# A change to a kernel

A Trainium2 kernel in Tile for eight cores. Each change is traced through the code before it is run; then its result is given, and at the end why.

## The inputs

From the reference program:

~~~python
D_MODEL = 2048
BATCH = 1
SEQ = 512
DEPTH = 2
MIX_WIDTH = 2048
CONV_WIDTH = 1024
CONV_KERNEL = 31
MOBA_HEADS = 8
MOBA_HEAD_DIM = 128
MOBA_WIDTH = MOBA_HEADS * MOBA_HEAD_DIM
MOBA_BLOCK = 256
MOBA_TOPK = 3
MOBA_QCHUNK = 32
EVEN_IN = 3 * CONV_WIDTH + 4 * MOBA_WIDTH
DSA_HEADS = 16
DSA_HEAD_DIM = 128
DSA_WIDTH = DSA_HEADS * DSA_HEAD_DIM
Q_LORA = 512
KV_LORA = 256
IDX_HEADS = 16
IDX_DIM = 64
DSA_TOPK_MAX = 256
DSA_QCHUNK = 128
ODD_IN = Q_LORA + KV_LORA + IDX_DIM + IDX_HEADS + DSA_WIDTH
N_EVEN = (DEPTH + 1) // 2
N_ODD = DEPTH // 2
EPS = 1e-6
kernel_name = 'hybrid_conformer_moba_dsa_block'
_drawn_inputs = setup_float32
def setup_float32(seed: int = 0) -> dict:
    key = jax.random.key(0)
    ks = jax.random.split(key, 24)
    f32 = jnp.float32
    out_mult = (2.0 * DEPTH) ** -0.5
    def w(k, shape, fan_in, mult=1.0):
        return jax.random.normal(k, shape, f32) * (mult * fan_in ** -0.5)
    def gain(k, shape):
        return 1.0 + 0.02 * jax.random.normal(k, shape, f32)
    def bias(k, shape):
        return 0.02 * jax.random.normal(k, shape, f32)
    return {
        'x': jax.random.normal(ks[0], (BATCH, SEQ, D_MODEL), f32),
        'even_norm': gain(ks[1], (N_EVEN, D_MODEL)),
        'even_w_in': w(ks[2], (N_EVEN, D_MODEL, EVEN_IN), D_MODEL),
        'even_b_glu': bias(ks[3], (N_EVEN, 2 * CONV_WIDTH)),
        'even_w_dw': w(ks[4], (N_EVEN, CONV_KERNEL, CONV_WIDTH), CONV_KERNEL),
        'even_b_dw': bias(ks[5], (N_EVEN, CONV_WIDTH)),
        'even_conv_ln_g': gain(ks[6], (N_EVEN, CONV_WIDTH)),
        'even_conv_ln_b': bias(ks[7], (N_EVEN, CONV_WIDTH)),
        'even_w_pw': w(ks[8], (N_EVEN, CONV_WIDTH, CONV_WIDTH), CONV_WIDTH),
        'even_b_pw': bias(ks[9], (N_EVEN, CONV_WIDTH)),
        'even_w_out': w(ks[10], (N_EVEN, MIX_WIDTH, D_MODEL), MIX_WIDTH, out_mult),
        'odd_norm': gain(ks[11], (N_ODD, D_MODEL)),
        'odd_w_in': w(ks[12], (N_ODD, D_MODEL, ODD_IN), D_MODEL),
        'odd_q_norm': gain(ks[13], (N_ODD, Q_LORA)),
        'odd_w_qb': w(ks[14], (N_ODD, Q_LORA, DSA_WIDTH), Q_LORA),
        'odd_kv_norm': gain(ks[15], (N_ODD, KV_LORA)),
        'odd_w_uk': w(ks[16], (N_ODD, DSA_HEADS, DSA_HEAD_DIM, KV_LORA), DSA_HEAD_DIM),
        'odd_w_uv': w(ks[17], (N_ODD, DSA_HEADS, KV_LORA, DSA_HEAD_DIM), KV_LORA),
        'odd_w_iq': w(ks[18], (N_ODD, Q_LORA, IDX_HEADS * IDX_DIM), Q_LORA),
        'odd_ik_ln_g': gain(ks[19], (N_ODD, IDX_DIM)),
        'odd_ik_ln_b': bias(ks[20], (N_ODD, IDX_DIM)),
        'odd_w_out': w(ks[21], (N_ODD, DSA_WIDTH, D_MODEL), DSA_WIDTH, out_mult),
        'final_norm': gain(ks[22], (D_MODEL,)),
    }
def setup_float32(seed=0):
    import zlib
    import numpy as np
    out = dict(_drawn_inputs(seed))
    spreads = {}
    factors = {'even_norm': 8.0,
     'even_b_glu': 8.0,
     'even_b_dw': 8.0,
     'even_conv_ln_g': 8.0,
     'even_conv_ln_b': 8.0,
     'even_b_pw': 8.0,
     'odd_norm': 6.607,
     'odd_q_norm': 8.0,
     'odd_kv_norm': 8.0,
     'odd_ik_ln_g': 8.0,
     'odd_ik_ln_b': 8.0,
     'final_norm': 2.824}
    for name, (base, spread) in spreads.items():
        noise = np.random.default_rng([zlib.crc32(name.encode()), seed]).standard_normal(out[name].shape)
        drawn = base * np.exp(spread * noise) if base else spread * noise
        out[name] = jnp.asarray(drawn.astype(out[name].dtype))
    for name, factor in factors.items():
        out[name] = (out[name] * factor).astype(out[name].dtype)
    return out
def setup_inputs():
    return {k: jnp.asarray(v).astype(jnp.bfloat16) for k, v in setup_float32(0).items()}
~~~

## The kernel

This version passes the check below. Parts that the changes do not touch are left out, as marked.

~~~python
from contextlib import ExitStack
from concourse import bass, mybir
from concourse.kernels.custom_comms.mesh import tile_mesh_alltoall_device
from concourse.libnrt import PhysicalAddress, logical_to_physical_core_id
from concourse.replica_groups import get_dma_mask_from_physical
F32 = mybir.dt.float32
BF = mybir.dt.bfloat16
F16 = mybir.dt.float16
I32 = mybir.dt.int32
AF = mybir.ActivationFunctionType
OP = mybir.AluOpType
AX = mybir.AxisListType
G8 = [list(range(8))]
T, D, P = 512, 2048, 128
EPS = 1e-6
NEG = -1.0e30
TOPK = 128
NI = 4
SC = 128.0 ** -0.5
def input_shard_spec():
    return {}
def kernel(tc, ins, outs):
    nc = tc.nc
    out = outs[0]
    x = ins["x"]
    w1 = ins["even_w_in"]
    w2 = ins["odd_w_in"]
    pid = nc.partition_id()
    ds = bass.ds
    def own(n, base=0):
        return ds(pid * n + base, n)
    with ExitStack() as st:
        sb = st.enter_context(tc.sbuf_pool(name="sb", bufs=1))
        wk = st.enter_context(tc.sbuf_pool(name="wk", bufs=2))
        ps = st.enter_context(tc.psum_pool(name="ps", bufs=4))
        pt = st.enter_context(tc.psum_pool(name="pt", bufs=2))
        st.enter_context(tc.manual_schedule(engines={mybir.EngineType.PE}))
        def acc():
            return ps.tile([P, 512], F32, name="acc", tag="acc")
        def small(shape, dt=F32):
            return pt.tile(shape, dt, name="sm", tag="sm")
        def tpb(shape, dt=BF):
            return pt.tile(shape, dt, name="tp", tag="tp")
        def tmp(tag, shape=None, dt=F32):
            return wk.tile(shape or [P, 512], dt, name="t" + tag, tag=tag)
        streams = iter(range(64))
        def allgather(d, s, pat):
            with tc.collective(replica_groups=G8, shared_outs=[d], sems=1, stream="x%d" % next(streams)) as cc:
                (sem,) = cc.sems
                inc = cc.remote_dma_broadcast_einops(d, s, remote_sem=sem, repeat=pat)
                cc.wait_inc(sem, inc, acquire=[d])
        def gather0(d, s):
            with tc.collective(replica_groups=G8, shared_outs=[d], sems=1, stream="x%d" % next(streams)) as cc:
                (sem,) = cc.sems
                for arm in tc.SwitchCoreId([mybir.EngineType.Pool], n=128):
                    rank = arm.logical % 8
                    phys = [logical_to_physical_core_id(arm.logical - rank + i, arm.node_id_4) for i in range(8)]
                    masks = [get_dma_mask_from_physical(p, phys[0]) for p in phys]
                    if rank == 0:
                        cc.wait_entry_barrier(synchronizes=[d])
                        cc.wait_inc(sem, sum(bin(m).count("1") for m in masks[1:]), acquire=[d])
                    else:
                        root = PhysicalAddress.from_phys(phys[0], node_id=arm.node_id_4)
                        cc.remote_dma(d[:, rank - 1, :], s, remote_sem=sem, pid=root.pnc, routing_id=root.rid,
                                      dma_engine_mask=masks[rank])
        def a2a(d, s):
            tile_mesh_alltoall_device(tc, d, s, replica_groups=G8, stream="x%d" % next(streams))
        wz = sb.tile([P, P], BF, name="wz")
        nc.vector.memset(wz[:], 0.0)
        wza = sb.tile([P, 1], F32, name="wza")
        nc.scalar.activation(wza[:], wz[:, 0:1], AF.Tanh)
        wzp = tpb([P, P], F32)
        for _ in range(27):
            nc.tensor.matmul(wzp[:], lhsT=wz[:], rhs=wz[:], start=True, stop=True)
        idf = sb.tile([P, P], F32, name="idf")
        nc.gpsimd.memset(idf[:], 0.0)
        nc.gpsimd.affine_select(out=idf[:], in_=idf[:], compare_op=OP.not_equal, fill=1.0, base=0,
                                pattern=[[-1, P]], channel_multiplier=1)
        idb = sb.tile([P, P], BF, name="idb")
        nc.vector.tensor_copy(idb[:], idf[:])
        vga = sb.tile([16, P], BF, name="vga")
        nc.sync.dma_start(out=vga[:], in_=ins["even_norm"][0, :].rearrange("(k p) -> k p", p=P))
        vec = sb.tile([P, P], BF, name="vec")
        nc.vector.memset(vec[:], 0.0)
        vcv = sb.tile([P, P], BF, name="vcv")
        nc.vector.memset(vcv[:], 0.0)
        xr = sb.tile([P, 4, 4, 512], BF, name="xr", tag="A")
        wa = sb.tile([P, 16, 2, P], BF, name="wa", tag="E")
        for c0, n in ((0, 256), (256, 256), (512, 512), (1024, 512), (1536, 512)):
            c = c0 // 512
            nc.sync.dma_start(out=xr[:, c, :, c0 % 512:c0 % 512 + n],
                              in_=x[0, :, c0:c0 + n].rearrange("(t p) f -> p t f", p=P))
            for j in range(2):
                nc.sync.dma_start(out=wa[:, c0 // P:(c0 + n) // P, j, :],
                                  in_=w1[0, c0:c0 + n, own(P, j * 1024)].rearrange("(k p) f -> p k f", p=P))
        GO, QN, KN, LG, LB, BP, IG, IB = 0, 16, 20, 22, 30, 38, 46, 47
        DW, B0, B1, BD = 0, 31, 32, 33
        def vrow(name, c0, n):
            nc.gpsimd.dma_start(out=vec[c0:c0 + n, :], in_=ins[name][0, :].rearrange("(k p) -> k p", p=P))
        nc.gpsimd.dma_start(out=vcv[B0:B0 + 1, :], in_=ins["even_b_glu"][0:1, own(P)])
        nc.gpsimd.dma_start(out=vcv[B1:B1 + 1, :], in_=ins["even_b_glu"][0:1, own(P, 1024)])
        nc.gpsimd.dma_start(out=vcv[DW:DW + 31, :], in_=ins["even_w_dw"][0, :, own(P)])
        nc.gpsimd.dma_start(out=vcv[BD:BD + 1, :], in_=ins["even_b_dw"][0:1, own(P)])
        vrow("even_conv_ln_g", LG, 8)
        vrow("even_conv_ln_b", LB, 8)
        vrow("even_b_pw", BP, 8)
        vrow("odd_norm", GO, 16)
        vrow("odd_q_norm", QN, 4)
        vrow("odd_kv_norm", KN, 2)
        nc.gpsimd.dma_start(out=vec[IG:IG + 1, 0:64], in_=ins["odd_ik_ln_g"][0:1, :])
        nc.gpsimd.dma_start(out=vec[IB:IB + 1, 0:64], in_=ins["odd_ik_ln_b"][0:1, :])
        wr = sb.tile([P, 5, 16, P], BF, name="wr", tag="B")
        for j, base in enumerate((5120, 4096, 3072, 6144, 2048)):
            nc.sync.dma_start(out=wr[:, j, :, :],
                              in_=w1[0, :, own(P, base)].rearrange("(k p) f -> p k f", p=P))
        xown = sb.tile([64, 2048], BF, name="xown", tag="XO")
        nc.sync.dma_start(out=xown[:], in_=x[0, own(64), :])
        wpw = sb.tile([P, 8, 1024], BF, name="wpw", tag="A")
        nc.sync.dma_start(out=wpw[:], in_=ins["even_w_pw"][0, :, :].rearrange("(k p) f -> p k f", p=P))
        wo = {}
        def wo_load(tag, k0, n, behind=None):
            w_ = sb.tile([P, n, 2048], BF, name="wo" + tag, tag=tag)
            if behind is not None:
                nc.gpsimd.tensor_copy(w_[0:1, 0, 0:1], behind)
            nc.sync.dma_start(out=w_[:], in_=ins["even_w_out"][0, k0 * P:(k0 + n) * P, :].rearrange("(k p) f -> p k f", p=P))
            for i in range(n):
                wo[k0 + i] = w_[:, i, :]
        wo_load("W0", 8, 4)
        wo_load("W1", 12, 4)
        idh = sb.tile([P, P], F16, name="idh")
        nc.vector.tensor_copy(idh[:], idf[:])
        nidb = sb.tile([P, P], BF, name="nidb")
        nc.vector.tensor_scalar(nidb[:], idf[:], NEG, None, OP.mult)
        onesf = sb.tile([P, P], F32, name="onesf")
        nc.vector.memset(onesf[:], 1.0)
        nhalf = sb.tile([P, 8], F32, name="nhalf")
        nc.vector.memset(nhalf[:], -0.5)
        cau = sb.tile([P, P], BF, name="cau")
        nc.gpsimd.memset(cau[:], 0.0)
        nc.gpsimd.affine_select(out=cau[:], in_=cau[:], compare_op=OP.is_ge, fill=1.0, base=0,
                                pattern=[[1, P]], channel_multiplier=-1)
        band = sb.tile([64, 960], F32, name="band", tag="PT")
        nc.gpsimd.memset(band[:], 0.0)
        nc.gpsimd.affine_select(out=band[:], in_=band[:], compare_op=OP.is_ge, fill=NEG, base=448,
                                pattern=[[-1, 960]], channel_multiplier=1)
        cb = sb.tile([P, 512], F32, name="cb")
        nc.gpsimd.memset(cb[64:128, :], 0.0)
        nc.gpsimd.tensor_copy(cb[0:64, :], band[:, ds(448 - pid * 64, 512)])
        steps = sb.tile([P, NI, 6], F32, name="steps")
        sgn = sb.tile([P, 5], F32, name="sgn")
        for i in range(NI):
            w = 5.0 ** -(i + 1)
            for h in range(2):
                hs = slice(64 * h, 64 * h + 64)
                nc.gpsimd.memset(steps[hs, i, 0:1], (1 + h) * w)
                nc.gpsimd.memset(steps[hs, i, 1:2], -(3 + h) * w)
            nc.gpsimd.memset(steps[:, i, 2:3], 0.0)
            nc.gpsimd.memset(steps[:, i, 3:4], w)
            nc.gpsimd.memset(steps[:, i, 4:5], -w)
            nc.gpsimd.memset(steps[:, i, 5:6], w * (1.0 - 2.0 ** -18))
        for i, v_ in enumerate((1.0, -1.0, 1.0, float(TOPK), float(2 * TOPK - T))):
            nc.gpsimd.memset(sgn[:, i:i + 1], v_)
        id2 = sb.tile([P, 64], F32, name="id2")
        nc.gpsimd.tensor_copy(id2[0:64, :], idf[0:64, 0:64])
        nc.gpsimd.tensor_copy(id2[64:128, :], idf[64:128, 64:128])
        iota8 = sb.tile([64, 8], F32, name="iota8")
        for i in range(8):
            nc.gpsimd.memset(iota8[:, i:i + 1], float(i))
        gap_ = tpb([P, 16])
        nc.tensor.transpose(gap_[:], vga[:], idb[0:16, 0:16])
        vg = sb.tile([P, 16], F32, name="vg")
        nc.vector.tensor_copy(vg[:], gap_[:])
        def bcast(v4, dst_ps, nt=4, np=P):
            for t in range(nt):
                nc.tensor.matmul(dst_ps[:, t * np:(t + 1) * np], lhsT=v4[:, t:t + 1].broadcast_to([np, P]),
                                 rhs=idf[0:np, 0:np], start=True, stop=True)
        def rsqrt(dst, src, n, np=P):
            nc.gpsimd.tensor_tensor(dst, src, nhalf[0:np, 0:n], OP.pow)
        def split(hi, lo, src):
            nc.scalar.copy(hi, src)
            nc.vector.tensor_tensor(lo, src, hi, OP.subtract)
        xh = sb.tile([P, 16, 512], BF, name="xh", tag="C")
        xl = sb.tile([P, 16, 512], BF, name="xl", tag="D")
        sq = sb.tile([P, 4, 4], F32, name="sq")
        one = sb.tile([P, 4], F32, name="one")
        sqat = (2, 4, 6, 9)
        av, ag = acc(), acc()
        tps = {}
        def x_t(k):
            tps[k] = tp = (tpb if k % 2 else small)([P, 512], BF)
            for t in range(4):
                nc.tensor.transpose(tp[:, t * P:(t + 1) * P], xr[:, k // 4, t, k % 4 * P:(k % 4 + 1) * P], idb[:])
        def x_m(k):
            tp = tps.pop(k)
            nc.scalar.activation(xh[:, k, :], tp[:], AF.Copy, scale=vg[:, k:k + 1])
            nc.vector.scalar_tensor_tensor(xl[:, k, :], tp[:], vg[:, k:k + 1], xh[:, k, :], OP.mult, OP.subtract)
            if k in sqat:
                b_ = sqat.index(k)
                nc.vector.tensor_tensor(one[:, b_:b_ + 1], xh[:, k, 0:1], xh[:, k, 0:1], OP.is_equal)
                for t in range(4):
                    junk = tmp("junk", [P, 512], BF)
                    if t % 2:
                        nc.scalar.activation(junk[:], xr[:, b_, t, :], AF.Square, scale=one[:, b_:b_ + 1],
                                             accum_out=sq[:, t, b_:b_ + 1])
                    else:
                        nc.vector.scalar_tensor_tensor(junk[:], xr[:, b_, t, :], one[:, b_:b_ + 1], xr[:, b_, t, :],
                                                       OP.mult, OP.mult, accum_out=sq[:, t, b_:b_ + 1])
            for j, a in enumerate((av, ag)):
                nc.tensor.matmul(a[:], lhsT=wa[:, k, j, :], rhs=xh[:, k, :], start=(k == 0), stop=False)
# ... lines 210 to 219 left out
        ms = sb.tile([P, 4], F32, name="ms")
        nc.vector.tensor_reduce(ms[:], sq[:], AX.X, OP.add)
        nc.vector.tensor_scalar(ms[:], ms[:], 1.0 / D, EPS, OP.mult, OP.add)
        rs1 = sb.tile([P, 4], F32, name="rs1")
        rsqrt(rs1[:], ms[:], 4)
        rsh = sb.tile([P, 2, 4], BF, name="rsh")
# ... lines 226 to 228 left out
        def proj(j, a=None, k0=0, k1=16):
            a = acc() if a is None else a
            for k in range(k0, k1):
                nc.tensor.matmul(a[:], lhsT=wr[:, j, k, :], rhs=xh[:, k, :], start=(k == 0), stop=False)
                nc.tensor.matmul(a[:], lhsT=wr[:, j, k, :], rhs=xl[:, k, :], start=False, stop=(k == 15))
            return a
# ... lines 235 to 240 left out
        r1 = sb.tile([P, 512], F32, name="r1", tag="R")
# ... lines 242 to 244 left out
        vc = sb.tile([P, P], F32, name="vc")
        nc.vector.tensor_copy(vc[:], vcp[:])
        def ccol(i):
            return vc[:, i:i + 1]
        hb1 = sb.tile([P, 1], F32, name="hb1")
        nc.vector.tensor_scalar(hb1[:], ccol(B1), 0.5, None, OP.mult)
        dwh = sb.tile([P, 31], F32, name="dwh")
        nc.vector.tensor_scalar(dwh[:], vc[:, DW:DW + 31], 0.5, None, OP.mult)
        u = sb.tile([P, 542], F32, name="u", tag="U")
# ... lines 254 to 263 left out
        vT = sb.tile([P, 512], F32, name="vT", tag="vT")
        nc.vector.tensor_tensor(vT[:], pv[:], r1[:], OP.mult)
        pk = proj(1)
        kT = sb.tile([P, 512], F32, name="kT", tag="kT")
        nc.vector.tensor_tensor(kT[:], pk[:], r1[:], OP.mult)
        y = sb.tile([P, 512], F32, name="y", tag="Y")
        yb_ = sb.tile([P, 512], F32, name="yb_", tag="gat")
# ... lines 271 to 279 left out
        yt = sb.tile([P, 8, 64], F32, name="yt", tag="yt")
# ... lines 281 to 284 left out
        wqb = sb.tile([P, 4, 256], BF, name="wqb")
        nc.sync.dma_start(out=wqb[:], in_=ins["odd_w_qb"][0, :, own(256)].rearrange("(k p) f -> p k f", p=P))
        wuk = sb.tile([P, 2, 256], BF, name="wuk")
        nc.sync.dma_start(out=wuk[:], in_=ins["odd_w_uk"][0, own(2), :, :].rearrange("h d c -> d h c"))
        wuv = sb.tile([P, 2, 2, P], BF, name="wuv")
        nc.sync.dma_start(out=wuv[:].rearrange("p h c d -> p (h c) d"),
                          in_=ins["odd_w_uv"][0, own(2), :, :].rearrange("h (c p) d -> p (h c) d", p=P))
        fnb = sb.tile([P, 256], BF, name="fnb")
        nc.sync.dma_start(out=fnb[:], in_=ins["final_norm"][own(256)].unsqueeze(0).broadcast_to([P, 256]))
        pq = proj(2)
        qT = sb.tile([P, 512], F32, name="qT", tag="qT")
# ... lines 296 to 299 left out
        vn = sb.tile([P, 4, P], F32, name="vn", tag="vn")
# ... lines 301 to 303 left out
        vt = sb.tile([P, P], F32, name="vt")
        nc.vector.tensor_copy(vt[:], vp[:])
        def col(i, n=P):
            return vt[0:n, i:i + 1]
        def vb(c0, n, w=64):
            return vt[:, c0:c0 + n].unsqueeze(2).broadcast_to([P, n, w])
        bph = sb.tile([P, 8], F32, name="bph")
        nc.vector.tensor_scalar(bph[:], vt[:, BP:BP + 8], 0.5, None, OP.mult)
        def gate2(a, r, dst):
            z = tmp("f32a")
            nc.vector.tensor_tensor(z[:], a[:], r, OP.mult)
            t_ = tmp("f32b")
            nc.scalar.activation(t_[:], z[:], AF.Tanh, scale=0.5)
            nc.vector.scalar_tensor_tensor(dst, t_[:], 1.0, z[:], OP.add, OP.mult)
        pbg = proj(3, None, 0, 2)
        pes = []
        for t in range(4):
            s = acc()
            w = (t + 1) * P
            nc.tensor.matmul(s[:, 0:w], lhsT=qT[:, t * P:(t + 1) * P], rhs=kT[:, 0:w], start=True, stop=False,
                             skip_group_check=True)
            nc.tensor.matmul(s[:, t * P:w], lhsT=cau[:], rhs=nidb[:], start=False, stop=True, skip_group_check=True)
            mx = wk.tile([P, 1], F32, name="mx", tag="mx")
            nc.vector.tensor_reduce(mx[:], s[:, 0:w], AX.X, OP.max, negate=True)
            pe = sb.tile([P, w], F32, name="pe%d" % t, tag=("pe0", "yas", "pe2", "ybr")[t])
            sm = wk.tile([P, 1], F32, name="smm", tag="smm")
            nc.scalar.activation(pe[:], s[:, 0:w], AF.Exp, bias=mx[:], accum_out=sm[:])
            nc.vector.reciprocal(sm[:], sm[:])
            nc.vector.tensor_scalar(pe[:], pe[:], sm[:], None, OP.mult)
            pes.append(pe)
        pbg = proj(3, pbg, 2, 11)
        with tc.high_priority(offset=150):
            yt2 = tmp("f32b", [P, 8, 64])
            nc.scalar.activation(yt2[:], yt[:], AF.Square)
            yr = sb.tile([P, 2, 64], F32, name="yr")
            for i, s_ in enumerate((yt, yt2)):
                nc.vector.tensor_reduce(yr[:, i, :], s_[:].rearrange("p r q -> p q r"), AX.X, OP.add)
            ys = small([64, 2])
            for i in range(2):
                nc.tensor.matmul(ys[:, i:i + 1], lhsT=yr[:, i, :], rhs=onesf[:, 0:1], start=True, stop=True)
            mu = sb.tile([64, 2], F32, name="mu")
            nc.vector.tensor_scalar(mu[:], ys[:], 1.0 / 1024, None, OP.mult)
            va = sb.tile([64, 2], F32, name="va")
# ... lines 347 to 349 left out
            cf1 = sb.tile([64, 2], F32, name="cf1")
# ... lines 351 to 353 left out
        with tc.high_priority(offset=150):
# ... lines 355 to 364 left out
            hh = sb.tile([P, 8, 2, 64], BF, name="hh", tag="hh")
            split(hh[:, :, 0, :], hh[:, :, 1, :], hf[:])
        PT = sb.tile([P, 4, 512], F32, name="PT", tag="PT")
        for t in range(4):
            tp = (small if t % 2 else tpb)([P, 4, P], F32)
            for kt in range(t + 1):
                nc.tensor.transpose(tp[:, kt, :], pes[t][:, kt * P:(kt + 1) * P], idf[:])
            nc.scalar.copy(PT[:, 0:t + 1, t * P:(t + 1) * P], tp[:, 0:t + 1, :])
        gb = sb.tile([P, 512], F32, name="gb", tag="g0")
        gate2(pbg, r1[:], gb[:])
        pag = proj(4)
        ga = sb.tile([P, 512], F32, name="ga", tag="g1")
        gate2(pag, r1[:], ga[:])
        gat = sb.tile([P, 8, 64], F32, name="gat", tag="gat")
        a2a(gat[:], ga[:].rearrange("p (s q) -> p s q", s=8))
        w2a = sb.tile([P, 8, 848], BF, name="w2a", tag="C")
        w2b = sb.tile([P, 8, 848], BF, name="w2b", tag="D")
        wlt = sb.tile([P, 10240], BF, name="wlt", tag="B")
# ... lines 383 to 397 left out
        ybs = sb.tile([P, 8, 2, 64], BF, name="ybs", tag="ybs")
        split(ybs[:, :, 0, :], ybs[:, :, 1, :], yf[:].rearrange("p (s q) -> p s q", s=8))
        ybr = sb.tile([P, 8, 2, 64], BF, name="ybr", tag="ybr")
# ... lines 401 to 410 left out
        yas = sb.tile([P, 8, 2, 64], BF, name="yas", tag="yas")
# ... lines 412 to 419 left out
        x2 = sb.tile([64, 2048], F32, name="x2", tag="PT")
        ssx = sb.tile([64, 4], F32, name="ssx")
        xx = sb.tile([64, 2, 8, 2, 256], BF, name="xx", tag="W0")
        xhs = sb.tile([P, 16, 64], BF, name="xhs", tag="yt")
        xall = sb.tile([P, 2, 8, 8, 64], BF, name="xall", tag="W1")
        def x2_m(c):
            for r in range(8):
                nc.tensor.matmul(xa[c][:], lhsT=yas[:, r, :, :].rearrange("p h q -> p (h q)"),
                                 rhs=wo[r][:, c * 512:(c + 1) * 512], start=False, stop=(r == 7))
        def x2_e(c):
            cs = slice(c * 512, (c + 1) * 512)
            lo_ = tmp("f32b", [64, 512])
            nc.scalar.copy(lo_[:], xa[c][64:128, :])
            nc.vector.tensor_tensor(x2[:, cs], xa[c][0:64, :], lo_[:], OP.add)
        xgs = {}
        def x2_t(c):
            xp = (small if c % 2 else tpb)([P, 4, 64], F32)
            for k in range(4):
                nc.tensor.transpose(xp[:, k, :], x2[:, (4 * c + k) * P:(4 * c + k + 1) * P], idf[0:64, 0:64])
            xgs[c] = xg = tmp("f32a", [P, 4, 64])
            nc.vector.tensor_tensor(xg[:], xp[:], vb(GO + 4 * c, 4), OP.mult)
        def x2_s(c):
            ks = slice(4 * c, 4 * c + 4)
            split(xo[:, ks, 0, :], xo[:, ks, 1, :], xgs[c][:])
            nc.scalar.copy(xhs[:, ks, :], xgs[c][:])
            if c % 2:
                g = c // 2
                allgather(xall[:, g, :, :, :].rearrange("p r k q -> p r (k q)"),
                          xhs[:, 8 * g:8 * g + 8, :].rearrange("p k q -> p (k q)"), "R p f -> S p R f")
        def x2_o(c):
            cs = slice(c * 512, (c + 1) * 512)
            junk = tmp("junk", [P, 512], BF)
            nc.scalar.activation(junk[0:64, :], x2[:, cs], AF.Square, accum_out=ssx[:, c:c + 1])
            xv = x2[:, cs].rearrange("q (s f) -> q s f", s=2)
            nc.gpsimd.tensor_copy(xx[:, 0, 2 * c:2 * c + 2, 0, :], xv)
            nc.gpsimd.tensor_tensor(xx[:, 0, 2 * c:2 * c + 2, 1, :], xv, xx[:, 0, 2 * c:2 * c + 2, 0, :], OP.subtract)
        z = sb.tile([64, 848], F32, name="z")
        zs = {}
        def z_m(c0, c1, k0, k1):
            if c0 not in zs:
                zs[c0] = acc()
            for k in range(k0, k1):
                w_ = (w2a if k < 8 else w2b)[:, k % 8, :]
                nc.tensor.matmul(zs[c0][:, 0:c1 - c0], lhsT=xo[:, k, :, :].rearrange("p h q -> p (h q)"), rhs=w_[:, c0:c1],
                                 start=(k == 0), stop=(k == 15))
        def z_e(c0, c1):
            zl = tmp("f32b", [64, 512])
            nc.scalar.copy(zl[:, 0:c1 - c0], zs[c0][64:128, 0:c1 - c0])
            nc.vector.tensor_tensor(z[:, c0:c1], zs[c0][0:64, 0:c1 - c0], zl[:, 0:c1 - c0], OP.add)
        gps = [acc(), None]
        def gate_mm(h, k0, k1):
            if gps[h] is None:
                gps[h] = acc()
            for k in range(k0, k1):
                nc.tensor.matmul(gps[h][:], lhsT=w2g[:, k, h * P:(h + 1) * P], rhs=xall[:, k // 8, :, k % 8, :],
                                 start=(k == 0), stop=(k == 15))
        AD = {mybir.EngineType.DVE, mybir.EngineType.Activation}
        with tc.manual_schedule(engines=AD), tc.high_priority(offset=400):
# ... lines 478 to 500 left out
            tsv = sb.tile([64, 5], F32, name="tsv")
            nc.vector.tensor_reduce(tsv[:, 4:5], ssx[:], AX.X, OP.add)
            vv = sb.tile([64, 4], F32, name="vv")
            nc.vector.tensor_scalar(vv[:, 3:4], tsv[:, 4:5], 1.0 / D, EPS, OP.mult, OP.add)
            ex = sb.tile([64, 1], F32, name="ex")
# ... lines 506 to 509 left out
            jk = tmp("junk", [P, 512], BF)
            nc.scalar.activation(jk[0:64, 0:64], z[:, 768:832], AF.Square, accum_out=tsv[:, 2:3])
            nc.scalar.activation(jk[0:64, 64:320], z[:, 512:768], AF.Square, accum_out=tsv[:, 1:2])
            nc.vector.tensor_reduce(tsv[:, 3:4], z[:, 768:832], AX.X, OP.add)
            ikm = sb.tile([64, 2], F32, name="ikm")
            nc.vector.tensor_scalar(ikm[:, 0:1], tsv[:, 3:4], 1.0 / 64, None, OP.mult)
# ... lines 516 to 519 left out
            iwv = sb.tile([P, 8], F32, name="iwv")
# ... lines 521 to 523 left out
            tc4 = sb.tile([64, 4], F32, name="tc4")
# ... lines 525 to 527 left out
            iwa = sb.tile([P, 8], F32, name="iwa")
            nc.scalar.activation(iwa[:], iwv[:], AF.Abs)
            iws = sb.tile([P, 8], F32, name="iws")
            nc.scalar.activation(iws[:], iwv[:], AF.Sign)
            zn = sb.tile([64, 256], F32, name="zn", tag="XO")
            nc.gpsimd.tensor_scalar(zn[:], z[:, 512:768], tc4[:, 1:2], None, OP.mult)
            ikn = sb.tile([64, 64], F32, name="ikn")
# ... lines 535 to 538 left out
            cqs = sb.tile([P, 2, 4, 64], BF, name="cqs", tag="hh")
# ... lines 540 to 542 left out
            ikf = sb.tile([64, 64], F32, name="ikf")
            nc.vector.tensor_scalar(ikf[:], ikp[:], col(IG, 64), col(IB, 64), OP.mult, OP.add)
            iks = sb.tile([P, 2, 64], BF, name="iks")
# ... lines 546 to 548 left out
            cqg = sb.tile([P, 4, 64], F32, name="cqg", tag="gat")
            nc.vector.tensor_tensor(cqg[:], cqp[:], vb(QN, 4), OP.mult)
            nc.vector.tensor_tensor(iks[0:64, 1, :], ikf[:], iks[0:64, 0, :], OP.subtract)
            ika = sb.tile([P, 8, 2, 64], BF, name="ika", tag="kT")
# ... lines 553 to 555 left out
        iq2 = sb.tile([P, 8, 2, 64], BF, name="iq2", tag="vT")
        iqps = {}
        def iq_m(g, l):
            if l == 0:
                iqps[g] = small([P, 4, 64])
            for m in range(4):
                for k in range(4):
                    nc.tensor.matmul(iqps[g][:, m, :], lhsT=wiq[:, k, (4 * g + m) * P:(4 * g + m + 1) * P],
                                     rhs=cqs[:, l, k, :], start=(m == 0 and k == 0 and l == 0),
                                     stop=(k == 3 and l == 1), skip_group_check=True)
        def iq_e(g):
            ms_ = slice(4 * g, 4 * g + 4)
            srcs = [iqps[g][h * 64:(h + 1) * 64, :, :] for h in range(2)]
            for h in range(2):
                nc.scalar.copy(iq2[0:64, ms_, h, :], srcs[h])
            for h in range(2):
                nc.vector.tensor_tensor(iq2[64:128, ms_, h, :], srcs[h], iq2[0:64, ms_, h, :], OP.subtract)
        st.enter_context(tc.manual_schedule(engines=AD))
        with tc.high_priority(offset=400):
# ... lines 575 to 583 left out
            jk = tmp("junk", [P, 512], BF)
            nc.scalar.activation(jk[0:64, :], z[:, 0:512], AF.Square, accum_out=tsv[:, 0:1])
            nc.vector.scalar_tensor_tensor(vv[:, 0:1], tsv[:, 0:1], 1.0 / 512, ex[:], OP.mult, OP.add)
            rsqrt(tc4[:, 0:1], vv[:, 0:1], 1, 64)
            latk = sb.tile([P, 2, 64], F16, name="latk")
            for k in range(2):
                nc.scalar.activation(latk[:, k, :], lnp[:, k, :], AF.Copy, scale=col(KN + k))
            latka = sb.tile([P, 8, 2, 64], F16, name="latka", tag="g1")
            allgather(latka[:].rearrange("p r k q -> p r (k q)"), latk[:].rearrange("p k q -> p (k q)"), "R p f -> S p R f")
            lata = sb.tile([P, 8, 4, 64], F16, name="lata", tag="PT")
            r2a = sb.tile([P, 8, 64], F32, name="r2a", tag="R")
            rbs = sb.tile([P, 2, 64], F32, name="rbs")
            r2o = sb.tile([P, 64], F32, name="r2o")
            lat = sb.tile([P, 4, 64], F16, name="lat")
            def lat_m():
                rb = tpb([P, 2, 64], F32)
                for i, c in enumerate((0, 3)):
                    bcast(tc4[:, c:c + 1], rb[:, i, :], 1, 64)
                nc.scalar.copy(rbs[:], rb[:])
                nc.gpsimd.tensor_tensor(lat[:], cqg[:], rbs[:, 0:1, :].broadcast_to([P, 4, 64]), OP.mult)
                allgather(lata[:].rearrange("p r k q -> p r (k q)"), lat[:].rearrange("p k q -> p (k q)"), "R p f -> S p R f")
                nc.gpsimd.tensor_copy(r2o[:], rbs[:, 1, :])
                allgather(r2a[:], r2o[:], "R p f -> S p R f")
            sacc = sb.tile([P, 512], F32, name="sacc", tag="Y")
            rl4 = sb.tile([P, 4, 512], F32, name="rl4", tag="W2")
            for m in range(8):
# ... lines 610 to 616 left out
                if m == 0:
                    nc.vector.scalar_tensor_tensor(sacc[:], rl, iws[:, 0:1], cb[:], OP.mult, OP.add)
                else:
                    nc.vector.scalar_tensor_tensor(sacc[:], rl, iws[:, m:m + 1], sacc[:], OP.mult, OP.add)
                if m == 3:
                    lat_m()
            gts = []
            for h in range(2):
                gts.append(sb.tile([P, 512], F32, name="go%d" % h, tag="g%d" % h))
            zgs = []
            def gate_z(h):
                zg = tmp("f32b")
                zgs.append(zg)
                nc.vector.tensor_tensor(zg[:], gps[h][:], r2a[:].rearrange("p r q -> p (r q)"), OP.mult)
                nc.scalar.activation(gts[h][:], zg[:], AF.Tanh, scale=0.5)
            def gate_g(h):
                nc.vector.scalar_tensor_tensor(gts[h][:], gts[h][:], 1.0, zgs[h][:], OP.add, OP.mult)
            dsa = sb.tile([P, 7168], F16, name="dsa", tag="D")
# ... lines 635 to 637 left out
            kvn = sb.tile([P, 4, 256], F16, name="kvn", tag="yt")
            qd = sb.tile([P, 2, 512], F16, name="qd", tag="yas")
# ... lines 640 to 648 left out
            def q_a(h):
                a = acc()
                for k in range(4):
                    nc.tensor.matmul(a[:], lhsT=wqb[:, k, h * P:(h + 1) * P], rhs=lata[:, :, k, :], start=(k == 0), stop=(k == 3))
                qas.append(a)
            def q_d(h):
                nc.scalar.mul(qd[:, h, :], qas[h][:], SC)
            def q_b(h):
                for c in range(2):
                    qbs[h, c] = b = acc()
                    nc.tensor.matmul(b[:], lhsT=wuk[:, h, c * P:(c + 1) * P], rhs=qd[:, h, :], start=True, stop=True)
            def q_l(h, c):
                nc.scalar.copy(ql[:, h, c, :], qbs[h, c][:])
# ... lines 662 to 671 left out
            sc2 = sb.tile([P, 512], F32, name="sc", tag="qT")
# ... lines 673 to 675 left out
            gm = sb.tile([P, P], F32, name="gm")
            nc.vector.tensor_reduce(gm[:], sc2[:].rearrange("q (c p) -> q p c", c=4), AX.X, OP.max)
            lo = sb.tile([P, 1], F32, name="lo")
            nc.vector.tensor_reduce(lo[:], gm[:], AX.X, OP.min)
            m8 = sb.tile([P, 8], F32, name="m8")
            nc.vector.max(out=m8[:], in_=gm[:])
            nc.vector.tensor_scalar(lo[:], lo[:], -1.0e29, None, OP.max)
            rg = sb.tile([P, 1], F32, name="rg")
            nc.vector.tensor_tensor(rg[:], m8[:, 7:8], lo[:], OP.subtract)
            stp = sb.tile([P, NI, 6], F32, name="stp")
            nc.vector.tensor_scalar(stp[:], steps[:], rg[:], None, OP.mult)
            late = sb.tile([1, 4], F32, name="late")
            def hold(g, src):
                nc.vector.tensor_tensor(late[:, g:g + 1], src, src, OP.is_equal)
                x_ = xall[0:1, g // 2, 0, 4 * (g % 2), 0:1]
                nc.gpsimd.tensor_tensor(x_, x_, late[:, g:g + 1], OP.mult)
            cj = sb.tile([P, 512], BF, name="cj", tag="ybs")
            cnt = sb.tile([P, NI, 2], F32, name="cnt")
            ge = sb.tile([P, NI, 4], F32, name="ge")
            nn = sb.tile([P, NI], F32, name="nn")
            bs = sb.tile([P, NI + 1, 3], F32, name="bs")
            pre = sb.tile([P, NI, 3], F32, name="pre")
            nc.vector.scalar_tensor_tensor(bs[:, 0, :], sgn[:, 0:3], lo[:], stp[:, 0, 0:3], OP.mult, OP.add)
            for i in range(NI):
                jk = tmp("junk", [P, 512], BF)
                nc.scalar.activation(jk[:], sc2[:], AF.Sign, bias=bs[:, i, 1:2], accum_out=cnt[:, i, 1:2])
                nc.vector.tensor_scalar(cj[:], sc2[:], bs[:, i, 0:1], None, OP.is_ge, OP.add, accum_out=cnt[:, i, 0:1])
                if i < NI - 1:
                    nc.vector.scalar_tensor_tensor(pre[:, i, :], sgn[:, 0:3], bs[:, i, 2:3], stp[:, i + 1, 0:3], OP.mult, OP.add)
                nc.vector.scalar_tensor_tensor(ge[:, i, 0:2], cnt[:, i, :], 1.0, sgn[:, 3:5], OP.mult, OP.is_ge,
                                               accum_out=ge[:, i, 2:3])
                for o_, i_ in ((0, 64), (64, 0)):
                    nc.vector.tensor_tensor(nn[o_:o_ + 64, i:i + 1], ge[o_:o_ + 64, i, 2:3], ge[i_:i_ + 64, i, 2:3], OP.add)
                if i < NI - 1:
                    nc.vector.scalar_tensor_tensor(bs[:, i + 1, :], stp[:, i, 3:6], nn[:, i:i + 1], pre[:, i, :], OP.mult, OP.add)
                else:
                    nc.vector.scalar_tensor_tensor(bs[:, i + 1, 2:3], stp[:, i, 5:6], nn[:, i:i + 1], bs[:, i, 2:3], OP.mult, OP.add)
                if i < 2:
                    q_l(1, i)
                if i > 0:
                    hold(i - 1, nn[0:1, i:i + 1])
            lof = bs[0:64, NI, 2:3]
            nlt = sb.tile([64, 1], F32, name="nlt")
            nc.vector.tensor_scalar(cj[0:64, :], sc, lof, None, OP.is_lt, OP.add, accum_out=nlt[:])
            hold(3, nlt[0:1, :])
            wn = sb.tile([64, 512], F32, name="wn", tag="U")
            nc.vector.scalar_tensor_tensor(wn[:], cj[0:64, :], -1.0e32, sc, OP.mult, OP.subtract)
            pos = sb.tile([64, 1], F32, name="pos")
            nc.vector.tensor_scalar(pos[:], nlt[:], -1.0, float(T - TOPK), OP.mult, OP.add)
            nc.vector.tensor_scalar(pos[:], pos[:], 0.0, 7.0, OP.max, OP.min)
            nc.vector.max(out=m8[0:64, :], in_=wn[:])
            oh = sb.tile([64, 8], F32, name="oh")
            nthr = sb.tile([64, 1], F32, name="nthr")
            nc.vector.scalar_tensor_tensor(oh[:], iota8[:], pos[:], m8[0:64, :], OP.is_equal, OP.mult, accum_out=nthr[:])
            ns = sb.tile([64, 512], F16, name="ns", tag="ybr")
            for g in range(2):
                gs = slice(256 * g, 256 * g + 256)
                nc.vector.tensor_scalar(ns[:, gs], sc[:, gs], -1.0, nthr[:], OP.mult, OP.is_gt)
                allgather(nsa[:, g, :, :], ns[:, gs], "R p f -> S p R f")
        gate_mm(1, 0, 16)
        a2a(xx[:, 1, :, :, :].rearrange("p s h f -> p s (h f)"), xx[:, 0, :, :, :].rearrange("p s h f -> p s (h f)"))
        wo2 = sb.tile([P, 16, 256], BF, name="wo2", tag="A")
        nc.sync.dma_start(out=wo2[:], in_=ins["odd_w_out"][0, :, own(256)].rearrange("(k p) f -> p k f", p=P))
        og = sb.tile([P, 4, 2, P], BF, name="og", tag="yas")
        oall = sb.tile([P, 4, 8, 2, P], BF, name="oall", tag="W2")
        PT2 = sb.tile([P, 2, 4, 512], F16, name="PT2", tag="W3")
        pea = sb.tile([P, 2, 4, 512], F16, name="pea", tag="B")
        dga = sb.tile([P, 2, 4, P], F16, name="dga", tag="U")
        nmx = sb.tile([P, 8], F32, name="nmx")
        sms = sb.tile([P, 8], F32, name="sms")
        ss, tts, avs, ols = {}, {}, {}, {}
        def ht(i):
            return i // 2 % 2, 2 * (i // 4) + i % 2
        def at_q(i):
            h, t = ht(i)
            ss[i] = s = acc()
            w = (t + 1) * P
            for c in range(2):
                nc.tensor.matmul(s[:, 0:w], lhsT=ql[:, h, c, t * P:(t + 1) * P], rhs=kvT[:, c, 0:w],
                                 start=(c == 0), stop=False, skip_group_check=True)
        def at_w(i, n):
            for _ in range(n):
                nc.tensor.matmul(ss[i][:], lhsT=wz[:], rhs=kvT[:, 0, :], start=False, stop=True, skip_group_check=True)
        def at_m(i):
            h, t = ht(i)
            w = (t + 1) * P
            for b in range(2):
                for g in range((w + 255) // 256):
                    k1 = min(w, 256 * g + 256)
                    nc.tensor.matmul(ss[i][64 * b:64 * b + 64, 256 * g:k1], lhsT=nidb[0:64, 0:64],
                                     rhs=nsa[:, g, 2 * t + b, 0:k1 - 256 * g],
                                     start=False, stop=(b == 1), skip_group_check=True)
        def at_s(i):
            at_q(i)
            at_m(i)
        def at_x(i):
            h, t = ht(i)
            w = (t + 1) * P
            nc.vector.tensor_reduce(nmx[:, i:i + 1], ss[i][:, 0:w], AX.X, OP.max, negate=True)
            nc.scalar.activation(pea[:, h, t, 0:w], ss[i][:, 0:w], AF.Exp, bias=nmx[:, i:i + 1], accum_out=sms[:, i:i + 1])
        def at_r(i):
            h, t = ht(i)
            nc.vector.reciprocal(sms[:, i:i + 1], sms[:, i:i + 1])
            nc.vector.tensor_scalar(dga[:, h, t, :], idb[:], sms[:, i:i + 1], None, OP.mult)
        def at_t(i):
            h, t = ht(i)
            tts[i] = tp = (small if i % 2 else tpb)([P, 4, P], F32)
            for kt in range(t + 1):
                nc.tensor.matmul(tp[:, kt, :], lhsT=pea[:, h, t, kt * P:(kt + 1) * P], rhs=dga[:, h, t, :],
                                 start=True, stop=True)
        def at_c(i, eng):
            h, t = ht(i)
            eng(PT2[:, h, 0:t + 1, t * P:(t + 1) * P], tts[i][:, 0:t + 1, :])
        def at_v(hf, h):
            q1 = hf * 256
            avs[hf, h] = a = small([P, 512]) if (hf, h) == (1, 0) else acc()
            for c in range(2):
                for kt in range(2 * hf + 2):
                    q0 = max(kt * P - q1, 0)
                    nc.tensor.matmul(a[:, c * 256 + q0:c * 256 + 256], lhsT=kvn[:, kt, c * P:(c + 1) * P],
                                     rhs=PT2[:, h, kt, q1 + q0:q1 + 256], start=(kt == 0), stop=(kt == 2 * hf + 1),
                                     skip_group_check=True)
        def at_l(hf, h):
            ols[hf, h] = ol = wk.tile([P, 2, 256], BF, name="ol", tag="ol")
            nc.scalar.copy(ol[:].rearrange("p c q -> p (c q)"), avs[hf, h][:])
        def at_o(hf, h):
            b = small([P, 256])
            for c in range(2):
                nc.tensor.matmul(b[:], lhsT=wuv[:, h, c, :], rhs=ols[hf, h][:, c, :], start=(c == 0), stop=(c == 1))
            nc.vector.scalar_tensor_tensor(og[:, 2 * hf:2 * hf + 2, h, :], b[:].rearrange("p (t q) -> p t q", t=2), 0.5,
                                           gts[h][:, hf * 256:hf * 256 + 256].rearrange("p (t q) -> p t q", t=2),
                                           OP.mult, OP.mult)
            if h == 1:
                for t in (2 * hf, 2 * hf + 1):
                    allgather(oall[:, t, :, :, :].rearrange("p r h q -> p r (h q)"),
                              og[:, t, :, :].rearrange("p h q -> p (h q)"), "R p f -> S p R f")
        fall = sb.tile([P, 4, 8, 130], I32, name="fall", tag="C")
        nc.gpsimd.memset(fall[:], 0)
        ot = [sb.tile([P, 2, 2048], BF, name="ot%d" % i, tag=("E", "D")[i]) for i in range(2)]
        fs = sb.tile([P, 4, 2], F32, name="fs")
        aas = {}
        def f_cols(t):
            return ((0, 128), (128, 256)) if t == 3 else ((0, 256),)
        def f_res(t):
            for i, (c0, c1) in enumerate(f_cols(t)):
                aas[t, i] = aa = tpb([P, 512], F32) if t == 3 else acc()
                for b in range(2):
                    for l in range(2):
                        nc.tensor.matmul(aa[64 * b:64 * b + 64, 0:c1 - c0], lhsT=idb[0:64, 0:64],
                                         rhs=xx[:, 1, 2 * t + b, l, c0:c1], start=(l == 0), stop=False, skip_group_check=True)
        def f_mm(t, r0=0, r1=8):
            for i, (c0, c1) in enumerate(f_cols(t)):
                for r in range(r0, r1):
                    for h in range(2):
                        nc.tensor.matmul(aas[t, i][:, 0:c1 - c0], lhsT=oall[:, t, r, h, :], rhs=wo2[:, 2 * r + h, c0:c1],
                                         start=False, stop=(h == 1 and r == 7), skip_group_check=True)
        def f_sq(t, i=0):
            c0, c1 = f_cols(t)[i]
            junk = tmp("junk", [P, 512], BF)
            nc.scalar.activation(junk[:, 0:c1 - c0], aas[t, i][:, 0:c1 - c0], AF.Square,
                                 accum_out=fall[:, t, 0, 128 + i:129 + i].bitcast(F32))
        def f_fin(t, i=0):
            c0, c1 = f_cols(t)[i]
            nc.vector.tensor_tensor(fall[:, t, 0, c0 // 2:c1 // 2].bitcast(BF), aas[t, i][:, 0:c1 - c0], fnb[:, c0:c1], OP.mult)
            if c1 == 256:
                gather0(fall[:, t, 1:8, :], fall[:, t, 0, :])
        def f_e1(t):
            fa = fall[:, t, :, :]
            nc.vector.tensor_reduce(fs[:, t, 0:1], fa[:, :, 128:130].bitcast(F32), AX.XY, OP.add)
            nc.vector.tensor_scalar(fs[:, t, 0:1], fs[:, t, 0:1], 1.0 / D, EPS, OP.mult, OP.add)
            rsqrt(fs[:, t, 1:2], fs[:, t, 0:1], 1)
        def f_e2(t, eng, r0, r1):
            fa = fall[:, t, r0:r1, 0:128].bitcast(BF)
            o_ = ot[t // 2][:, t % 2, r0 * 256:r1 * 256].rearrange("p (r f) -> p r f", r=r1 - r0)
            if eng is nc.scalar:
                nc.scalar.activation(o_, fa, AF.Copy, scale=fs[:, t, 1:2])
            else:
                nc.vector.tensor_scalar(o_, fa, fs[:, t, 1:2], None, OP.mult)
        def f_st(t, r0, r1):
            nc.sync.dma_start(out=out[0, t * P:(t + 1) * P, r0 * 256:r1 * 256], in_=ot[t // 2][:, t % 2, r0 * 256:r1 * 256])
        cpv, cpa = nc.vector.tensor_copy, nc.scalar.copy
        gate_z(0)
        gate_z(1)
        at_q(0)
        at_q(1)
        at_q(2)
        at_w(2, 3)
        at_m(0)
        at_x(0)
        at_m(1)
        at_x(1)
        at_q(3)
        at_m(2)
        at_r(0)
        at_x(2)
        at_m(3)
        at_w(3, 2)
        at_r(1)
        at_t(0)
        at_x(3)
        at_s(4)
        at_t(1)
        at_w(4, 1)
        at_c(0, cpv)
        at_c(1, cpa)
        at_r(2)
        at_t(2)
        at_r(3)
        at_q(5)
        at_t(3)
        at_m(5)
        at_w(5, 1)
        at_c(2, cpv)
        at_c(3, cpa)
        at_x(4)
        gate_g(0)
        at_v(0, 0)
        at_v(0, 1)
        at_l(0, 0)
        at_l(0, 1)
        at_x(5)
        gate_g(1)
        at_q(6)
        at_r(4)
        at_o(0, 0)
        at_o(0, 1)
        at_m(6)
        at_t(4)
        at_x(6)
        at_q(7)
        at_m(7)
        at_r(5)
        at_t(5)
        f_res(0)
        f_res(1)
        at_c(4, cpv)
        at_x(7)
        at_c(5, cpa)
        at_r(6)
        f_res(2)
        at_t(6)
        f_res(3)
        at_r(7)
        at_t(7)
        at_v(1, 0)
        at_c(6, cpv)
        at_c(7, cpa)
        at_l(1, 0)
        at_v(1, 1)
        at_o(1, 0)
        at_l(1, 1)
        f_mm(0, 0, 2)
        at_o(1, 1)
        f_mm(0, 2, 8)
        f_sq(0)
        f_fin(0)
        f_mm(1)
        f_sq(1)
        f_fin(1)
        f_mm(2)
        f_sq(2)
        f_e1(0)
        f_fin(2)
        f_e1(1)
        f_e2(0, nc.vector, 0, 8)
        f_mm(3)
        f_sq(3, 0)
        f_fin(3, 0)
        f_sq(3, 1)
        f_fin(3, 1)
        with tc.If(pid == 0):
            f_st(0, 0, 8)
            f_e2(1, nc.vector, 0, 6)
            f_e2(1, nc.scalar, 6, 8)
            f_st(1, 0, 8)
            f_e1(2)
            f_e2(2, nc.vector, 0, 6)
            f_e2(2, nc.scalar, 6, 8)
            f_st(2, 0, 8)
            f_e1(3)
            f_e2(3, nc.vector, 0, 4)
            f_e2(3, nc.scalar, 6, 8)
            f_st(3, 0, 4)
            f_e2(3, nc.vector, 4, 6)
            f_st(3, 4, 8)
~~~

## The check

Each version is built for the chip and then run in the instruction-level simulator with its race detector on. The run must end, and the outputs must be finite and agree with the reference within bounds. A version can fail by a data race, a semaphore race, a deadlock, NaN or inf, wrong values, a read of memory that it has not written, or a refusal by the build. The simulator fills memory that was never written with NaN and refuses most reads of bytes that still belong to an earlier tile. Tile gives a tile its slot at its first write; tiles of one tag take their slots in the order in which the code first writes them, while other ready work may be reordered; a deadlock over slots is found when the kernel is built. The race detector takes semaphore waits and drains, with what follows from them, as order. Queue order serves between TensorE's matmuls and transposes, except in the row-tile case below; on another engine it does not order a compute instruction's write after an earlier compute instruction's read, whatever the distance. It also counts as data races, when nothing orders them, two engines on one PSUM bank and 32-partition quadrant, reads included; two matmuls from different row tiles of one tiling mode into one bank and quadrant; and two Pool instructions in which different Q7 cores both read or both write the same 16 partitions, the cores being counted from each operand's start partition. A wait on an engine's compute instruction covers its earlier compute instructions. Most reads of SBUF or PSUM bytes last written under another tensor's name are refused, padding included.

## Change 1, to the kernel above

~~~diff
--- before.py
+++ after.py
@@ -56,13 +56,11 @@
                     rank = arm.logical % 8
                     phys = [logical_to_physical_core_id(arm.logical - rank + i, arm.node_id_4) for i in range(8)]
                     masks = [get_dma_mask_from_physical(p, phys[0]) for p in phys]
+                    root = PhysicalAddress.from_phys(phys[0], node_id=arm.node_id_4)
+                    cc.remote_dma(d[:, rank, :], s, remote_sem=sem, pid=root.pnc, routing_id=root.rid,
+                                  dma_engine_mask=masks[rank])
                     if rank == 0:
-                        cc.wait_entry_barrier(synchronizes=[d])
-                        cc.wait_inc(sem, sum(bin(m).count("1") for m in masks[1:]), acquire=[d])
-                    else:
-                        root = PhysicalAddress.from_phys(phys[0], node_id=arm.node_id_4)
-                        cc.remote_dma(d[:, rank - 1, :], s, remote_sem=sem, pid=root.pnc, routing_id=root.rid,
-                                      dma_engine_mask=masks[rank])
+                        cc.wait_inc(sem, sum(bin(m).count("1") for m in masks), acquire=[d])
         def a2a(d, s):
             tile_mesh_alltoall_device(tc, d, s, replica_groups=G8, stream="x%d" % next(streams))
         wz = sb.tile([P, P], BF, name="wz")
@@ -809,8 +807,8 @@
                 for t in (2 * hf, 2 * hf + 1):
                     allgather(oall[:, t, :, :, :].rearrange("p r h q -> p r (h q)"),
                               og[:, t, :, :].rearrange("p h q -> p (h q)"), "R p f -> S p R f")
+        fin = sb.tile([P, 4, 130], I32, name="fin", tag="kT")
         fall = sb.tile([P, 4, 8, 130], I32, name="fall", tag="C")
-        nc.gpsimd.memset(fall[:], 0)
         ot = [sb.tile([P, 2, 2048], BF, name="ot%d" % i, tag=("E", "D")[i]) for i in range(2)]
         fs = sb.tile([P, 4, 2], F32, name="fs")
         aas = {}
@@ -833,15 +831,16 @@
             c0, c1 = f_cols(t)[i]
             junk = tmp("junk", [P, 512], BF)
             nc.scalar.activation(junk[:, 0:c1 - c0], aas[t, i][:, 0:c1 - c0], AF.Square,
-                                 accum_out=fall[:, t, 0, 128 + i:129 + i].bitcast(F32))
+                                 accum_out=fin[:, t, 128 + i:129 + i].bitcast(F32))
         def f_fin(t, i=0):
             c0, c1 = f_cols(t)[i]
-            nc.vector.tensor_tensor(fall[:, t, 0, c0 // 2:c1 // 2].bitcast(BF), aas[t, i][:, 0:c1 - c0], fnb[:, c0:c1], OP.mult)
+            nc.vector.tensor_tensor(fin[:, t, c0 // 2:c1 // 2].bitcast(BF), aas[t, i][:, 0:c1 - c0], fnb[:, c0:c1], OP.mult)
             if c1 == 256:
-                gather0(fall[:, t, 1:8, :], fall[:, t, 0, :])
+                w = 128 + len(f_cols(t))
+                gather0(fall[:, t, :, 0:w], fin[:, t, 0:w])
         def f_e1(t):
             fa = fall[:, t, :, :]
-            nc.vector.tensor_reduce(fs[:, t, 0:1], fa[:, :, 128:130].bitcast(F32), AX.XY, OP.add)
+            nc.vector.tensor_reduce(fs[:, t, 0:1], fa[:, :, 128:128 + len(f_cols(t))].bitcast(F32), AX.XY, OP.add)
             nc.vector.tensor_scalar(fs[:, t, 0:1], fs[:, t, 0:1], 1.0 / D, EPS, OP.mult, OP.add)
             rsqrt(fs[:, t, 1:2], fs[:, t, 0:1], 1)
         def f_e2(t, eng, r0, r1):
~~~

### Trace

1. Hunks in order.
 - `gather0`: every rank now issues `cc.remote_dma(d[:, rank, :], s, ...)` to the root. Rank 0's `wait_entry_barrier` goes, and its wait count covers all eight masks instead of `masks[1:]`.
 - New tile `fin`, [128, 4, 130] I32, tag "kT". `nc.gpsimd.memset(fall[:], 0)` is removed.
 - `f_sq` and `f_fin` write `fin` instead of `fall[:, t, 0, ...]`. The gather's destination becomes `fall[:, t, :, 0:w]`, with w = 129 for t = 0..2 and 130 for t = 3.
 - `f_e1` reduces columns `128:128 + len(f_cols(t))` instead of `128:130`.

2. Shapes of the gather. `s = fin[:, t, 0:w]` is [128, w], and `d[:, rank, :]` on `fall[:, t, :, 0:w]` is [128, w] with rank 0..7. Before, d had seven rows and the index was rank - 1, 0..6; now it has eight rows and the index is 0..7. Both fit the tile's eight rows. For t = 0 a partition row is 129 * 4 = 516 bytes, for t = 3 it is 520. All starts are 4-byte aligned.

3. Does any gather send an unwritten word of `fin`? For t = 0, `f_sq(0)` writes column 128 and `f_fin(0)` writes columns 0:128 through the BF bitcast; the gather sends 0:129. Column 129 is unwritten, but it is outside w. For t = 3, `f_sq(3, 0)` writes 128, `f_fin(3, 0)` writes 0:64, `f_sq(3, 1)` writes 129 and `f_fin(3, 1)` writes 64:128. Only that last call has `c1 == 256`, so the gather comes after all four. Every sent word is written under the name `fin`.

4. Does the new tag user fit? "kT" holds `kT` (512 * 4 = 2048 bytes) and `ika` (8 * 2 * 64 * 2 = 2048 bytes). `fin` is 4 * 130 * 4 = 2080 bytes, so the slot grows by 32 bytes before padding; the growth is small. Order in the tag is kT, ika, fin. `ika` is filled and used in the indexer, before the attention stage; its exact readers are in left-out lines. `f_sq(0)`, the first write of `fin`, comes long after in the code. No printed reader of `ika` depends on `fin`, so no slot cycle appears.

5. Engine legality. The activation writes its accumulator as F32 in SBUF, and the VectorE multiply has one tensor input from PSUM (`aas`) and one from SBUF (`fnb`). That stays within the one-PSUM-tensor-input limit the Trainium skill states under "PSUM — Partial Sum Buffer". The operand kinds are unchanged; only the SBUF destination moved.

6. Is rank 0's wait satisfiable and complete? Rank 0 waits for the sum of the popcounts of `masks[0]` to `masks[7]`, and each rank r sends with `dma_engine_mask=masks[r]`, rank 0 included. Senders and wait agree by the same rule the earlier count used for ranks 1 to 7. What mask a core gets towards itself is not printed; whatever it is, the same value enters the send and the sum. `acquire=[d]` covers all eight rows. For t = 0 rank 0's later reads, columns 0:128 in `f_e2` and 128:129 in `f_e1`, lie inside d.

7. The removed entry barrier: can a peer write `fall` on core 0 while `w2a` still lives in that slot? `wait_entry_barrier(synchronizes=[d])` stood in the only arm that sent nothing. Now rank 0 has a send too, and the `allgather` helper likewise sends and waits without naming a barrier. The helpers' handling of the barrier is not printed, so no fault follows from these lines alone.

8. The removed memset: what did it cover? It wrote all 4 * 8 * 130 words of `fall` on every core, under the name `fall`. Two things used that. One is column 129 for t = 0..2, which the narrowed `f_e1` no longer reads. The other is rows that no DMA fills. After the change the only writers of `fall` are the `cc.remote_dma` calls, and each is addressed to `root.pnc`, the physical core of rank 0. Thus on cores 1 to 7 nothing writes a byte of `fall`.

9. Does any core besides 0 read `fall`? The tail of the code runs, before `with tc.If(pid == 0):`, these lines: `f_e1(0)`, `f_e1(1)` and `f_e2(0, nc.vector, 0, 8)`. They are outside the conditional, so all eight cores execute them. `f_e1(0)` does `nc.vector.tensor_reduce(fs[:, t, 0:1], fa[:, :, 128:129].bitcast(F32), AX.XY, OP.add)`: eight words per partition, rows 0 to 7. `f_e2(0, ...)` then reads columns 0:128 of all eight rows.

10. Followed on core 3. Before the change, row 0 of `fall[:, 0]` held core 3's own figures (`f_sq` and `f_fin` wrote there) and rows 1:8 held the memset zeros; the reduction was defined although its result was unused. Now core 3's figures lie in `fin`, its send puts row 3 into core 0's `fall`, and its own `fall[:, 0, 0:8, 128]` has had no write. The bytes belong to the slot of tag "C": `xh` at 16 * 512 * 2 = 16384 bytes, then `w2a` at 8 * 848 * 2 = 13568 bytes. For t = 0 the words sit at byte offsets r * 520 + 512, that is 512 to 4152, all inside the span of `w2a`.

11. Could the collective itself count as a write on cores 1 to 7? `shared_outs=[d]` tells the scheduler that d is an output, which gives `fall` its slot and orders the later readers. It moves no bytes. The rank arms for 1 to 7 contain only a send to the root. So the bytes stay as `w2a` left them, last written under another tensor's name, and the read is refused. Whether the values would have been finite does not matter, and the results on these cores would not have been stored anyway, since `f_st` is inside the conditional.

12. The other `fall` reads. `f_e1(1)` on cores 1 to 7 meets the same fault at the t = 1 offsets. `f_e1(2)`, `f_e1(3)` and the later `f_e2` calls are under `pid == 0`, where all rows arrive. On core 0 itself, rows 0 to 7 of t = 0 are written by the eight sends before the reduction. The fault is confined to seven cores but does not depend on timing.

13. Weighing. Slots, shapes, send counts and `fin` coverage show no fault in the printed lines; the helper's entry barrier and the self-mask stay unseen. The unconditional `f_e1(0)` on cores 1 to 7 reads `fall` with no write of that name, on every schedule. The forecast is a refused read of another tile's leftover bytes at that reduction.

Verdict before the run: it reads memory that it has not written, or goes out of bounds (chance of passing: 6 in 100).

### Result

The version read memory that it had not written, or went out of bounds.

~~~text
concourse.bass_interp.WorkerFailure: Worker process crashed during simulation: 2 (exit code 1), 3 (exit code 1), 4 (exit code 1), 5 (exit code 1), 6 (exit code 1), 7 (exit code 1), 8 (exit code 1)
Worker 2 raised RuntimeError: Attempt to read data for sbuf tensor fall_1660 (id: 208) accessed memory that's potentially conflicting with
- w2a_905 (line 378, id: 116)
(The other workers' errors are in this exception's `raised`, and on stderr.)
~~~

## Trying a fix

Steps 8 to 11 found it: workers 2 to 8 are likely cores 1 to 7, where `fall_1660` has no writer and `w2a_905` left the bytes. Besides `f_e1(0)`, `f_e1(1)` and `f_e2(0, nc.vector, 0, 8)` read it unconditionally. Only the root needs these reads; gating them keeps the memset out.

~~~diff
--- before.py
+++ after.py
@@ -934,8 +934,5 @@
         f_mm(2)
         f_sq(2)
-        f_e1(0)
         f_fin(2)
-        f_e1(1)
-        f_e2(0, nc.vector, 0, 8)
         f_mm(3)
         f_sq(3, 0)
@@ -944,4 +941,7 @@
         f_fin(3, 1)
         with tc.If(pid == 0):
+            f_e1(0)
+            f_e1(1)
+            f_e2(0, nc.vector, 0, 8)
             f_st(0, 0, 8)
             f_e2(1, nc.vector, 0, 6)
~~~

All readers of `fall` then run only where `pid == 0`, where eight sends fill every word read. `f_e1(2)` already acquires a gather inside that block, and `ot1` is first written there, so the pattern is established for `ot0` and `fs`. Slot space is unchanged. The remaining risk is a fault the refusal hid on core 0: its send to itself, the count from `masks[0]`, or the entry ordering without `wait_entry_barrier`. Chance of passing: 80 in 100.

The patched version passed the check.

The run confirms that no other fault of the check was hidden behind the refusal; the patched version was not run on a chip. The patch cures the fault: no core other than 0 reads `fall` any more. It gives up the place of `f_e1(0)`, `f_e1(1)` and `f_e2(0, nc.vector, 0, 8)` ahead of `f_mm(3)`. Writing `fall` once on every core, ahead of the gathers, would also give the bytes a writer, but it would bring back the removed write.

## Why change 1 failed

The deciding rule, that most reads of SBUF or PSUM bytes last written under another tensor's name are refused, comes from the check. Before the change `nc.gpsimd.memset(fall[:], 0)` protected the same tail lines by writing the whole tile on every core. Only the checker objects: the stale values would reach `fs` and `ot` on cores whose `f_st` calls, the only printed stores to `out`, are inside the conditional.

The trace in hindsight. Steps 8 to 11 decided it, and they hold. Step 8 says "Two things used that", column 129 and unfilled rows; for t = 3 column 129 is also read, but `f_sq(3, 1)` writes it, so the count holds. The offsets in step 10 recount correctly: 7 * 520 + 512 = 4152.

Step 7 rested on unprinted helper code. The patched version has neither `wait_entry_barrier` in `gather0` nor the memset, and it passes, so that doubt raised no fault in the check. The same run answers the self-mask doubt of step 6 and the "kT" slot of step 4.

To carry over. When a gather to one root loses the memset of its destination, list every read of that destination outside the root's conditional and find who writes those bytes on the other cores.
